# A change to a kernel

A Trainium2 kernel in Tile. Each change is traced through the code before it is run; then its result is given, and at the end why.

## The inputs

From the reference program:

~~~python
D_MODEL = 1024
BATCH = 1
SEQ = 512
DEPTH = 2
PLE_DIM = 256
GRID_W = 64
EPS = 1e-6
ROPE_THETA = 10000.0
HA = 4
DH_A = 64
DV_A = 2 * DH_A
WIDTH_A = HA * DV_A
QBLK = 128
CB = 512
CONV_W = 31
HC = 8
DC = 64
WIDTH_C = HC * DC
NA_KR = 8
NA_KC = 16
D_FF = int(math.ceil(8 * D_MODEL / 3 / 256) * 256)
COLS = [
    HA * 2 * DH_A,
    HA * 2 * DH_A,
    WIDTH_A,
    2 * CB,
    WIDTH_C,
    WIDTH_C,
    WIDTH_C,
    3 * D_MODEL,
]
SPLITS = list(np.cumsum(COLS)[:-1].tolist())
D_IN = int(sum(COLS))
kernel_name = "hybrid_diffattn_conformer_natten_block"
_drawn_inputs = setup_inputs
def setup_inputs(seed: int = 0) -> dict:
    key = jax.random.key(seed)
    ks = iter(jax.random.split(key, 32))
    L, D = DEPTH, D_MODEL
    def nrm(shape, scale):
        return jax.random.normal(next(ks), shape, jnp.float32) * scale
    def gain(shape):
        return 1.0 + nrm(shape, 0.02)
    return {
        "x": nrm((BATCH, SEQ, D), 1.0),
        "p": nrm((DEPTH, BATCH, SEQ, PLE_DIM), 1.0),
        "norm_mix": gain((L, D)),
        "w_in": nrm((L, D, D_IN), D ** -0.5),
        "lam_q1": nrm((L, DH_A), 0.1),
        "lam_k1": nrm((L, DH_A), 0.1),
        "lam_q2": nrm((L, DH_A), 0.1),
        "lam_k2": nrm((L, DH_A), 0.1),
        "subln_g": gain((L, DV_A)),
        "conv_w": nrm((L, CONV_W, 1, CB), CONV_W ** -0.5),
        "conv_b": nrm((L, CB), 0.02),
        "cln_g": gain((L, CB)),
        "cln_b": nrm((L, CB), 0.02),
        "rpb": nrm((L, HC, 2 * NA_KR - 1, 2 * NA_KC - 1), 0.02),
        "w_br_a": nrm((L, WIDTH_A, D), WIDTH_A ** -0.5),
        "w_br_b": nrm((L, CB, D), CB ** -0.5),
        "w_br_c": nrm((L, WIDTH_C, D), WIDTH_C ** -0.5),
        "w_o": nrm((L, D, D), D ** -0.5),
        "norm_ffn": gain((L, D)),
        "w_ffn_gate": nrm((L, D, D_FF), D ** -0.5),
        "w_ffn_up": nrm((L, D, D_FF), D ** -0.5),
        "w_ffn_down": nrm((L, D_FF, D), D_FF ** -0.5),
        "norm_ple": gain((L, D)),
        "w_ple_in": nrm((L, PLE_DIM, D), PLE_DIM ** -0.5),
        "w_ple_gate": nrm((L, D, D), D ** -0.5),
        "norm_final": gain((D,)),
    }
def setup_inputs(seed=0):
    import zlib
    import numpy as np
    out = dict(_drawn_inputs(seed))
    spreads = {}
    factors = {'norm_mix': 2.743,
     'subln_g': 5.781,
     'conv_b': 3.297,
     'cln_g': 5.805,
     'cln_b': 6.187,
     'rpb': 8.0,
     'norm_ffn': 3.454,
     'norm_ple': 8.0,
     'norm_final': 2.804}
    for name, (base, spread) in spreads.items():
        noise = np.random.default_rng([zlib.crc32(name.encode()), seed]).standard_normal(out[name].shape)
        drawn = base * np.exp(spread * noise) if base else spread * noise
        out[name] = __import__('jax').numpy.asarray(drawn.astype(out[name].dtype))
    for name, factor in factors.items():
        out[name] = (out[name] * factor).astype(out[name].dtype)
    return out
~~~

## The kernel

This version passes the check below. Parts that the changes do not touch are left out, as marked.

~~~python
import math
import numpy as np
import concourse.bass as bass
import concourse.bacc as bacc
import concourse.tile as tile
from concourse import mybir
from concourse.bass_utils import run_bass_kernel_spmd
from concourse.masks import make_identity
F32 = mybir.dt.float32
F32R = mybir.dt.float32r
I32 = mybir.dt.int32
AF = mybir.ActivationFunctionType
# ... lines 13 to 16 left out
P = 128
L = 2
S = 512
GW = 64
GR = 8
D = 1024
KD = 8
HA = 4
HC = 8
CB = 512
CONV_W = 31
HALO = CONV_W // 2
# ... lines 29 to 36 left out
PARTS = ((0, 4), (4, 8), (8, 11))
KP = KD // 2
EPS = 1e-6
OFF_QA, OFF_KA, OFF_VA, OFF_GLU = 0, 512, 1024, 1536
# ... lines 41 to 53 left out
class Net:
# ... lines 55 to 57 left out
        self.phase = "pre"
# ... lines 59 to 61 left out
        self.live = []
# ... lines 63 to 74 left out
        ph, self.phase = self.phase, e[2]
# ... lines 76 to 80 left out
        self.phase = ph
    def tick(self):
# ... lines 83 to 86 left out
        if self.queue and max(self.free, self.queue[0][0]) <= self.now:
            _, gen, ph, gap = self.queue.pop(0)
# ... lines 89 to 92 left out
    def later(self, gen, delay, gap):
        self.queue.append((self.now + delay, gen, self.phase, gap))
# ... lines 95 to 97 left out
    def chunk(self):
        self.chunks += 1
        if self.chunks % 4 == 0:
            self.tick()
    def ready(self, fn):
        if self.rb is not None:
            fn()
        else:
            self.wait.append((self.phase, fn))
# ... lines 107 to 109 left out
    def sb(self, tag, shape, dt=F32, bufs=None):
        return self.pool.tile(shape, dt, name=self.nm(tag), tag=tag, bufs=bufs or self.bufs[tag])
    def parts_of(self, tag, shape, n, dt=F32):
        t = self.sb(tag, [P, n, *shape], dt)
        return [t[:, k] for k in range(n)]
    def ps(self, tag, shape=(P, 512), dt=F32):
        return self.psum.tile(list(shape), dt, name=self.nm(tag), tag=tag, bufs=self.pbufs[tag])
    def act(self, out, in_, func, table=None, **kw):
        i = self.nc.scalar.activation(out, in_, func, **kw)
        if table is not None:
            if table != self.act_set:
                self.act_prev, self.act_now, self.act_set = self.act_now, [], table
            for q in self.act_prev:
                self.tc.add_manual_dep(
                    i.ins, q,
                    mybir.DependencyInfo(mybir.DependencyClass.NoSync, mybir.DependencyReason.DATA),
                    reason="table",
                )
            self.act_now.append(i.ins.name)
        return i
    def tt(self, out, a, b, op):
        return self.nc.vector.tensor_tensor(out, a, b, op)
    def stt(self, out, a, s, b, op0, op1):
        return self.nc.vector.scalar_tensor_tensor(out, a, s, b, op0, op1)
    def split(self, hi, lo, src):
        self.act(hi, src, AF.Copy)
        self.tt(lo, src, hi.bitcast(F32), ALU.subtract)
    def weights(self, ap, n):
        with self.tc.high_priority(offset=min(self.w_ahead, self.tc.cur_priority - self.p0)):
            raw = self.sb("wr", [P, 1024])
            hi = self.sb("wh", [P, 1024], F32R)
            lo = self.sb("wl", [P, 1024], F32R)
            self.nc.sync.dma_start(raw[:, :n], ap[:, :n])
            self.split(hi[:, :n], lo[:, :n], raw[:, :n])
        return hi, lo
    def mm3(self, out, wh, wl, ah, al, first, last):
        mm = self.nc.tensor.matmul
        mm(out, wh, ah, start=first, stop=False)
        mm(out, wh, al, start=False, stop=False)
        mm(out, wl, ah, start=False, stop=last)
    def gemm(self, out, ap, acts, first=True, last=True):
        n = len(acts)
        for o in range(0, n, 8):
            c = min(8, n - o)
            wh, wl = self.weights(ap[:, o * P:(o + c) * P], c * P)
# ... lines 155 to 160 left out
    def pair(self, outs, aps, acts):
        n = len(acts)
        ws = [self.weights(ap, n * P) for ap in aps]
        for ks in (range(n - 2), range(n - 2, n)):
# ... lines 165 to 172 left out
        st = self.ps("tr", (P, 4, P))
# ... lines 174 to 213 left out
    def operand(self, x, g, h):
# ... lines 215 to 218 left out
        hi, lo = self.halves(h)
        self.act(hi, x, AF.Copy, scale=g)
        self.stt(lo, x, g, hi.bitcast(F32), ALU.mult, ALU.subtract)
        return h
    def halves(self, h):
        return h if isinstance(h, tuple) else (h[:, 0, :], h[:, 1, :])
# ... lines 225 to 241 left out
        self.bufs = dict(wr=3, wh=3, wl=3, h=8, qk=2, kh=1, v=4, pt=2, y=5, z=5, x=4, t=7, rp=2,
                         e=2, a=3, r=3, ss=1, sm=8, rc=4, b=2, s=8)
        self.bg, self.w_ahead = BG, 400
        self.pbufs = dict(mm=3, sc=2, tr=2, av=1)
        with tc.tile_pool(name="sb", bufs=1) as self.pool, \
                tc.tile_pool(name="ps", bufs=1, space=PSUM) as self.psum, \
# ... lines 248 to 256 left out
    def opening(self):
        nc, a = self.nc, self.a
        self.parts = self.sb("par", [P, PAR], bufs=1)
        self.small()
        mix = slice(0, KD)
        xc = [t for _ in range(KD // 2) for t in self.parts_of("x", [512], 2)]
        nc.sync.dma_start(xc[0], a["xT"][0])
        nc.scalar.dma_start(self.parts[:, mix], a["par"][:, mix])
        self.consts()
        warm = self.ps("av")
        for _ in range(WARM):
# ... lines 268 to 270 left out
        lows = [t for _ in range(2) for t in self.parts_of("qk", [1024], 2, F32R)]
        raws = {"t": [self.sb("t", [P, P]) for _ in range(4)],
                "rp": [t[:, 0:384] for _ in range(2) for t in self.parts_of("rp", [512], 2)],
                "e": [t for _ in range(2) for t in self.parts_of("e", [512], 2)]}
        for m in range(4):
            src = a["w_in"][0, (OFF_GLU + (0 if m % 2 else CB)) // P + m // 2]
            blocks.append((src, self.sb("y", [P, 1024], F32R), lows[m],
                           self.ps("sc" if m == 3 else "mm")))
        self.first = [b[3] for b in blocks]
        h, st = [], []
        self.i, self.phase = 0, "glu"
        for k in range(KD):
            if k > 1:
                nc.sync.dma_start(xc[k], a["xT"][k])
            pieces = {0: (0, P, "t"), 1: (P, 512, "rp"), 4: (512, 1024, "e")}
            if k == 0:
                nc.scalar.dma_start(raws["t"][0], blocks[0][0][:, 0:P])
                nc.scalar.dma_start(xc[1], a["xT"][1])
                nc.scalar.dma_start(self.parts[:, KD:], a["par"][:, KD:])
            h.append(self.operand(xc[k], self.par(0, "mix", k), FIRST[0][k]))
            if k in pieces:
                c0, c1, tag = pieces[k]
                for m, (src, wh, wl, _) in enumerate(blocks):
# ... lines 294 to 296 left out
                    self.split(wh[:, c0:c1], wl[:, c0:c1], raw)
            s = slice(k * P, k * P + P)
            for src, wh, wl, ps in blocks:
                self.mm3(ps, wh[:, s], wl[:, s], *self.halves(h[k]), k == 0, k == KD - 1)
            if k:
                self.sumsq(k - 1, xc[k - 1], st)
            if k == KD - 1:
# ... lines 304 to 308 left out
    def small(self):
# ... lines 310 to 315 left out
        for tag, n in (("lam", 2 * L), ("nlam", L), ("subg", L), ("power", 4)):
            self.sb(tag, [P, n], bufs=1)
        self.sb("gap", [P, GAP], bufs=1)
    def par(self, i, name, k=0):
        off = {"mix": 0, "ffn": 8, "ple": 16, "sub": 24, "cb": 25, "lg": 29, "lb": 33, "cw": 37}
        c = L * PAR_L + k if name == "fin" else i * PAR_L + off[name] + k
        return self.parts[:, c:c + 1]
    def consts(self):
# ... lines 324 to 332 left out
        self.act(self.sb("rc", [P, 1]), self.ones[:, 0:1], AF.Sigmoid, table="sigmoid")
        self.ones_r = self.sb("onesr", [P, P], F32R, bufs=1)
        nc.vector.tensor_copy(self.ones_r, self.ones)
    def lambdas(self):
        nc, a = self.nc, self.a
        lv = self.sb("t", [P, 2, 2 * L * 64])
        nc.sync.dma_start(lv, a["lam"])
        pr = self.sb("t", [P, 2 * L, 64])
        self.tt(pr, lv[:, 0, :].rearrange("p (a b) -> p a b", b=64),
                lv[:, 1, :].rearrange("p (a b) -> p a b", b=64), ALU.mult)
        ls = self.sb("lam", [P, 2 * L], bufs=1)
        nc.vector.tensor_reduce(out=ls, in_=pr, op=ALU.add, axis=AX.X)
        self.act(ls, ls, AF.Exp, table="exp")
        self.nlam = self.sb("nlam", [P, L], bufs=1)
        self.tt(self.nlam, ls[:, 0:L], ls[:, L:2 * L], ALU.subtract)
        self.subg = self.sb("subg", [P, L], bufs=1)
        for i in range(L):
            v = self.nlam[:, i:i + 1]
            nc.vector.tensor_scalar(v, v, lam_init(i), -1.0, ALU.add, ALU.mult)
            nc.vector.tensor_scalar(self.subg[:, i:i + 1], self.par(i, "sub"),
                                    1.0 - lam_init(i), None, ALU.mult)
    def layer(self, i, h, xsrc, xs):
# ... lines 355 to 387 stand in the diff
        self.merge_a(ya, acc)
        conv = self.run(self.conv(cs, yb))
        pairs = self.inputs()
        for m in range(4, KD):
            self.gate_b(gb, m, AF.Sigmoid, "sigmoid")
            for n in ((0, 1), (2,), (3, 4), (5,))[m - 4]:
                self.input_block(pairs, n)
        self.drain(conv)
        mg = self.merge_b(yb, acc, gb)
        x, h = self.w_o(mg, xsrc)
        h = self.ffn(h, x)
        return self.ple(h, x, xs, self.inputs())
    def proj(self, col0, tag="mm"):
        if self.first:
            return self.first.pop(0)
# ... lines 403 to 415 stand in the diff
            pg = self.proj(OFF_GLU + CB + j * P, "sc" if self.i == 0 and j == 2 else "mm")
            def gate(pg=pg, sg=sg):
                self.tt(sg, pg, self.rb, ALU.mult)
                self.act(sg, sg, AF.Sigmoid, table="sigmoid")
            self.ready(gate)
# ... lines 421 to 435 stand in the diff
            c = self.sb("z", [P, 512])
            cs.append(c)
            for d in range(CONV_W):
                w = self.par(self.i, "cw", j * CONV_W + d)
                src = zf[:, d * GR:d * GR + 512]
                if d == 0:
                    yield self.nc.vector.tensor_scalar(c, src, w, self.par(self.i, "cb", j),
                                                       ALU.mult, ALU.add)
                else:
                    yield self.stt(c, src, w, c, ALU.mult, ALU.add)
    def background(self, after, n):
        ph, self.phase = self.phase, "conv"
        for _ in range(n):
            i = next(self.todo, None)
            if i is not None:
                self.tc.add_manual_dep(
# ... lines 452 to 454 left out
        self.phase = ph
    def conv(self, cs, ys):
        self.phase = "conv"
        nc, i = self.nc, self.i
        for _ in self.todo:
# ... lines 460 to 467 left out
        st = []
        for j, c in enumerate(cs):
            self.stt(c, mu, -1.0 / CB, c, ALU.mult, ALU.add)
            self.sumsq(j, c, st)
        def done(col, rb):
            for j, c in enumerate(cs):
                self.tt(c, c, rb, ALU.mult)
                sg = self.sb("t", [P, 512])
                self.act(sg, c, AF.Sigmoid, table="sigmoid",
                         scale=self.par(i, "lg", j), bias=self.par(i, "lb", j))
                self.nc.vector.tensor_scalar(c, c, self.par(i, "lg", j), self.par(i, "lb", j),
                                             ALU.mult, ALU.add)
                if j % 2 == 0:
                    two = self.parts_of("qk", [2, 512], 2, F32R)
                y = two[j % 2]
                self.tt(c, c, sg, ALU.mult)
                self.split(y[:, 0, :], y[:, 1, :], c)
                ys.append(y)
# ... lines 486 to 515 stand in the diff
        k2 = self.sb("x", [P, 2, 512], F32R)
        nats = self.parts_of("kh", [512], 2, F32R)
        for s, off in enumerate((OFF_QC, OFF_KC)):
            ps = self.proj(off + pr * P)
            f = 1.0 if s else 0.125
            nat, low = nats[s], self.sb("t", [P, 512], F32R)
            if pr == 0:
                t = low.bitcast(F32)
                self.stt(t, ps, f, self.rb, ALU.mult, ALU.mult)
                ps, f = t, 1.0
            self.act(nat, ps, AF.Copy, scale=f)
            self.background(self.stt(low, ps, f, nat.bitcast(F32), ALU.mult, ALU.subtract),
                            self.bg["natten"])
            self.stack(nat, low, st4[:, 2 * s:2 * s + 2], k2 if s else None)
# ... lines 530 to 536 stand in the diff
                for u in range(2):
# ... lines 538 to 555 stand in the diff
        head = 2 * pr + u
        b = self.sb("b", [P, 2, NW])
        with self.tc.high_priority(offset=100):
            nc.sync.dma_start(b, self.a["bias"][i, head, half])
        es = []
        m = self.sb("s", [P, 6])
        two = self.sb("e", [P, 2, NW + 64])
        for t in range(2):
            qt = 2 * half + t
            sc = self.ps("sc", (P, NW))
            self.scores(sc, st4, k2, u, slice(qt * P, (qt + 1) * P),
                        slice(KEY0[qt], KEY0[qt] + NW))
            nc.vector.tensor_tensor_reduce(
                out=b[:, t], in0=sc, in1=b[:, t], scale=-1.0, scalar=3.0e38,
                op0=ALU.add, op1=ALU.min, accum_out=m[:, t:t + 1])
            wide = half != t
            e = two[:, t, 0:NW + 64 * wide]
            own = slice(64 * (qt == 1), 64 * (qt == 1) + NW)
            if wide:
                pad = slice(0, 64) if qt == 1 else slice(NW, NW + 64)
                nc.gpsimd.memset(e[:, pad], 0.0)
            self.act(e[:, own], b[:, t], AF.Exp, table="exp", scale=-1.0, bias=m[:, t:t + 1],
                     accum_out=m[:, 2 + t:3 + t])
            es.append((e, e[:, own]))
        nc.vector.reciprocal(m[:, 4:6], m[:, 2:4])
        for t, (_, own) in enumerate(es):
            self.act(own, own, AF.Copy, scale=m[:, 4 + t:5 + t])
        yield 2
        pt = self.ps("tr", (P, 2, 256))
        pt2 = self.ps("tr", (P, P))
        p2 = self.sb("a", [P, P], F32R)
        for t, (e, _) in enumerate(es):
            qt = 2 * half + t
            c0 = 64 * (qt == 2)
            ts = slice(t * P, (t + 1) * P)
            if qt == 2:
                nc.tensor.transpose(pt2, e[:, 0:P], self.ident)
            for c in range(2):
                nc.tensor.transpose(pt[:, c, ts], e[:, c0 + c * P:c0 + (c + 1) * P], self.ident)
            if qt == 1:
                nc.tensor.transpose(pt2, e[:, NW - 64:NW + 64], self.ident)
            if half != t:
                ws = ts
        pp = self.sb("pt", [P, 2, 2, 256], F32R)
        self.split(pp[:, 0], pp[:, 1], pt)
# ... lines 601 to 607 stand in the diff
        hc = u * 256 + (pr % 2) * P
# ... lines 609 to 616 stand in the diff
        self.tt(y[rs, 1, qs], y[rs, 1, qs].bitcast(F32), av[ro], ALU.add)
    def gate_c(self, acc, m):
        self.phase = "gatec"
        ps = self.proj(OFF_G + 2 * D + m * P)
        if m % 2 == 0:
            acc += self.parts_of("x", [512], 2)
        self.background(self.act(acc[m], ps, AF.Copy), self.bg["gatec"])
    def branch_c(self, acc, ys):
        self.phase = "branchc"
        for m in range(KD):
            ps = self.ps("mm")
            self.gemm(ps, self.a["w_br_c"][self.i, m], ys)
            self.background(self.tt(acc[m], acc[m], ps, ALU.mult), self.bg["branchc"])
    def merge_a(self, ys, acc):
        self.phase = "mergea"
        for m in range(KD):
            ps = self.proj(OFF_G + m * P)
            g = self.sb("t", [P, 512])
            self.background(self.act(g, ps, AF.Sigmoid, table="sigmoid"), self.bg["mergea"])
            pb = self.ps("mm")
            self.gemm(pb, self.a["w_br_a"][self.i, m], ys)
            self.tt(g, g, pb, ALU.mult)
            self.background(self.tt(acc[m], acc[m], g, ALU.add), self.bg["mergea2"])
    def gate_b(self, gs, m, func, table):
        self.phase = "gateb"
        ps = self.proj(OFF_G + D + m * P)
        if m % 2 == 0:
            gs += self.parts_of("v", [512], 2)
        self.background(self.act(gs[m], ps, func, table=table), self.bg["gateb"])
    def merge_b(self, ys, acc, gs):
        self.phase = "mergeb"
        out = []
        for m in range(KD):
            pb = self.ps("mm")
            self.gemm(pb, self.a["w_br_b"][self.i, m], ys)
            self.tt(gs[m], gs[m], pb, ALU.mult)
            self.tt(acc[m], acc[m], gs[m], ALU.add)
            mg = self.sb("y" if m < 5 else "v", [P, 2, 512], F32R)
            self.split(mg[:, 0, :], mg[:, 1, :], acc[m])
            out.append(mg)
        return out
    def scores(self, out, st4, k2, u, qs, ks):
        for n, st in enumerate((st4[:, 2 + u], k2[:, u])):
            self.nc.tensor.matmul(out, st4[:, u, qs], st[:, ks], start=n == 0, stop=n == 1)
    def diff_in(self, head, st, ys):
        self.phase = "diff"
        if head == 0:
            st["tabs"] = []
            for t in range(2):
                c = self.sb("r", [P, 512])
                self.nc.sync.dma_start(c, self.a["rope"][t])
                st["tabs"].append(c)
        st4 = self.sb("qk", [P, 4, 512], F32R)
        k2 = self.sb("x", [P, 2, 512], F32R)
        nats = self.parts_of("kh", [512], 2, F32R)
        for s, off in enumerate((OFF_QA, OFF_KA)):
            ps = self.proj(off + head * P)
            raw, rot = self.parts_of("rp", [512], 2)
            self.act(raw, ps, AF.Copy, scale=1.0 if s else 0.125)
            for b in range(4):
                o = b ^ 1
                self.nc.sync.dma_start(rot[32 * b:32 * b + 32], raw[32 * o:32 * o + 32])
            self.background(self.tt(raw, raw, st["tabs"][0], ALU.mult), self.bg["diff"])
            self.tt(rot, rot, st["tabs"][1], ALU.mult)
            self.tt(raw, raw, rot, ALU.add)
            nat, low = nats[s], raw.bitcast(F32R)
            self.split(nat, low, raw)
            self.stack(nat, low, st4[:, 2 * s:2 * s + 2], k2 if s else None)
# ... lines 685 to 693 stand in the diff
        box[qt] = self.probs(st4, k2, qt, box["s0"])
        if t == 0:
            return
        yield 3
        ats = [box[2 * half], box[2 * half + 1]]
        pps = []
        for kp in range(2):
            pt = self.ps("tr", (P, 2, 256))
            for u in range(2):
                for t in range(2):
                    kc = 2 * kp + u
                    nc.tensor.transpose(pt[:, u, t * P:(t + 1) * P],
                                        ats[t][:, kc * P:(kc + 1) * P], self.ident)
            pp = self.sb("pt", [P, 2, 2, 256], F32R)
            self.split(pp[:, 0], pp[:, 1], pt)
            pps.append(pp)
        yield 2
        if half == 0:
            box["av"] = self.ps("av")
        av = box["av"]
# ... lines 714 to 720 stand in the diff
            return
        eps = self.sb("sm", [P, 4])
        self.stt(eps, box["s0"], EPS, box["s0"], ALU.mult, ALU.mult)
        o = self.sb("t", [P, 512])
        sq = self.sb("ss", [P, 512])
        self.act(sq, av, AF.Square)
        self.act(o, av, AF.Copy, scale=self.subg[:, i:i + 1])
        def done(col, bc):
            self.tt(o, o, bc, ALU.mult)
            y = self.sb("y", [P, 2, 512], F32R)
            self.split(y[:, 0, :], y[:, 1, :], o)
            ys.append(y)
        yield from self.norm(sq, P, (1, 2), done, spread=False, eps=eps)
    def probs(self, st4, k2, qt, s0):
        nc, i = self.nc, self.i
        qs = slice(qt * P, (qt + 1) * P)
        m = self.sb("s", [P, 10])
        es = []
        for u in range(2):
            sc = self.ps("sc")
            self.scores(sc, st4, k2, u, qs, slice(0, 512))
            nc.vector.tensor_reduce(out=m[:, u:u + 1], in_=sc, op=ALU.max, axis=AX.X, negate=True)
            e = self.sb("e" if u else "a", [P, 512])
            self.act(e, sc, AF.Exp, table="exp", bias=m[:, u:u + 1],
                     accum_out=m[:, 3:4] if u else s0[:, qt:qt + 1])
            es.append(e)
        nc.vector.reciprocal(m[:, 4:5], m[:, 3:4])
        self.stt(m[:, 5:6], m[:, 4:5], self.nlam[:, i:i + 1], s0[:, qt:qt + 1],
                 ALU.mult, ALU.mult)
        self.stt(es[0], es[1], m[:, 5:6], es[0], ALU.mult, ALU.add)
        return es[0]
    def w_o(self, mg, xsrc):
        self.phase = "wo"
        xs, st = [], []
        ts = [None] * KP
        for m in range(KD):
            if m % 2 == 0:
                two = self.parts_of("x", [512], 2)
            xo = two[m % 2]
            self.nc.sync.dma_start(xo, xsrc[m])
            if m == 0:
                both = [self.ps("mm") for _ in range(2)]
# ... lines 763 to 765 left out
            else:
                ps = self.ps("mm")
                self.gemm(ps, self.a["w_o"][self.i, m], mg)
            self.tt(xo, xo, ps, ALU.add)
            if m == KD - 1:
                self.sumsq(m, xo, st)
            if m % 2 == 0:
                ts[m // 2] = self.halves_in(m // 2, xo)
            else:
                self.halves_out(ts[m // 2], xo)
            if m < KD - 1:
                self.sumsq(m, xo, st)
            xs.append(xo)
        self.main_norm(st[0])
        return xs, [t["out"] for t in ts]
    def halves_in(self, kp, x):
        if kp == 2:
            big = [self.sb("qk", [P, 8, 256], F32R) for _ in range(2)]
            hi, lo = [[(b[:, 0:4], 0, 4), (b[:, 4:7], 4, 7)] for b in big]
        else:
            tag = "v" if kp == 3 else "h"
            four = [self.sb(tag, [P, 4, 256], F32R) for _ in range(4)]
            hi, lo = [[(b[0], 0, 4), (b[1][:, 0:3], 4, 7)] for b in (four[0:2], four[2:4])]
        bases = [self.sb("z", [P, 4, 256]) for _ in range(2)]
        raw = [bases[j // 4][:, j % 4] for j in range(7)]
        other = self.sb("t", [P, 256])
        g = self.par(self.i, "ffn", 2 * kp)
        self.act(raw[0], x[:, 0:256], AF.Copy, scale=g)
        self.act(other, x[:, 256:], AF.Copy, scale=g)
        self.tt(raw[3], raw[0], other, ALU.subtract)
        out = [(h[:, j], l[:, j]) for (h, a, z), (l, _, _) in zip(hi, lo) for j in range(z - a)]
        return dict(kp=kp, bases=bases, raw=raw, other=other, hi=hi, lo=lo, out=out)
    def halves_out(self, t, x):
        raw = t["raw"]
        g = self.par(self.i, "ffn", 2 * t["kp"] + 1)
        self.act(raw[1], x[:, 0:256], AF.Copy, scale=g)
        self.act(raw[6], x[:, 256:], AF.Copy, scale=g)
        self.stt(raw[2], raw[3], -1.0, raw[6], ALU.mult, ALU.subtract)
        self.tt(raw[4], raw[6], t["other"], ALU.subtract)
        self.stt(raw[5], raw[2], -1.0, raw[1], ALU.mult, ALU.subtract)
        for (h, a, z), (l, _, _), b in zip(t["hi"], t["lo"], t["bases"]):
            self.split(h, l, b[:, 0:z - a])
    def parted(self, raw):
        hi = self.sb("wh", [P, 2, KP, P], F32R)
        lo = self.sb("wl", [P, 2, KP, P], F32R)
        raw = raw.rearrange("p (a k c) -> p a k c", a=2, c=P)
        self.follow(self.act(hi, raw, AF.Copy), "act")
        self.follow(self.tt(lo, raw, hi.bitcast(F32), ALU.subtract), "dve")
# ... lines 814 to 833 left out
                        raw[s] = self.sb("rp", [P, 1024])
# ... lines 835 to 891 left out
    def product(self, bank, op, ts, j, kps, first):
        mm = self.nc.tensor.matmul
        hi, lo = op
        for kp in kps:
            th, tl = ts[kp][j]
            for u in range(2):
                begin = first and kp == 0 and u == 0
                for n, (w, t) in enumerate(((hi, th), (hi, tl), (lo, th))):
                    mm(bank[:, u], w[:, u, kp], t, start=begin and n == 0, stop=False,
                       skip_group_check=True)
            self.chunk()
    def down(self, p, mids, done):
        first, end = PARTS[p]
# ... lines 905 to 910 left out
        def prep(m):
            hi, lo = self.sb("wh", [P, 1024], F32R), self.sb("wl", [P, 1024], F32R)
            self.split(hi[:, :n * P], lo[:, :n * P], blocks[m]["raw"][:, :n * P])
            blocks[m]["w"] = hi, lo
        def run(m, ks):
            if 0 in ks:
                blocks[m]["ps"] = self.ps("mm")
            hi, lo = blocks[m]["w"]
# ... lines 919 to 930 left out
    def mid(self, f, g):
# ... lines 932 to 941 left out
        self.phase = "ffn"
        i = self.i
        st, hn, mids, items = [], [], {}, []
# ... lines 945 to 953 left out
        for p, (first, end) in enumerate(PARTS):
# ... lines 955 to 959 left out
        for n, (load, _, _) in enumerate(items):
# ... lines 961 to 970 left out
        for n, (_, _, use) in enumerate(items):
# ... lines 972 to 980 left out
    def inputs(self):
        self.phase = "pin"
        pairs = []
        for k in range(2):
            r = self.sb("t", [P, 512])
            self.nc.sync.dma_start(r, self.a["pT"][self.i, k])
            hi, lo = self.parts_of("e", [512], 2, F32R)
# ... lines 988 to 991 left out
        self.phase = "pin"
        ps = self.ps("sc")
# ... lines 994 to 1002 left out
        self.phase = "ple"
        nc, i = self.nc, self.i
        last = i == L - 1
        hn, st = [], []
# ... lines 1007 to 1011 left out
                pg = self.ps("mm")
            if m == 0:
                nxt = self.ps("mm")
# ... lines 1015 to 1042 left out
        self.main_norm(st[0], (3, 2), x=x)
# ... lines 1044 to 1051 left out
    def final(self, h, x, pairs, hn, most):
        nc, i, mm = self.nc, self.i, self.nc.tensor.matmul
        def side_by_side(src, k0, n):
            raw = self.sb("wr", [P, n, 2, P])
            hi, lo = self.sb("wh", [P, n, 2 * P], F32R), self.sb("wl", [P, n, 2 * P], F32R)
            with self.tc.high_priority(offset=self.w_ahead):
                for b in range(2):
                    nc.sync.dma_start(raw[:, :, b], src[KD - 2 + b][:, k0 * P:(k0 + n) * P]
                                      .rearrange("p (a b) -> p a b", b=P))
                self.split(hi, lo, raw.rearrange("p a b c -> p a (b c)"))
            return [(hi[:, k], lo[:, k]) for k in range(n)]
# ... lines 1063 to 1065 left out
        rows = [self.sb("y", [P, D]) for _ in range(4)]
        def products(out, ws, acts, t, ks):
            ts = slice(t * P, (t + 1) * P)
            for k in ks:
                hi, lo = self.halves(acts[k])
                a, z = k == 0, k == len(acts) - 1
                mm(out, hi[:, ts], ws[k][0], start=a, stop=False)
                mm(out, hi[:, ts], ws[k][1], start=False, stop=False)
                mm(out, lo[:, ts], ws[k][0], start=False, stop=z)
        def turn(tag, src, t):
            o = self.ps(tag, (P, 4, P))
            for u, a in enumerate(src):
                nc.tensor.transpose(o[:, u], a[:, t * P:(t + 1) * P], self.ident)
            return o.rearrange("p a b -> p (a b)")
        def finish(t):
            g = self.sb("t", [P, 256])
            self.act(g, pgs[t], AF.Sigmoid, table="sigmoid", scale=rbs[:, t:t + 1])
            self.tt(g, g, pis[t], ALU.mult)
            v = self.sb("a", [P, 256])
            self.tt(v, g, pair[t][:, 256:], ALU.add)
            q = self.sb("t", [P, 256])
            s = self.sb("s", [P, 1])
            nc.vector.tensor_tensor_reduce(
                out=q, in0=v, in1=v, scale=1.0, scalar=0.0, op0=ALU.mult, op1=ALU.add,
                accum_out=s)
            ms = self.sb("sm", [P, 1])
            self.stt(ms, s, 1.0 / D, part[:, t:t + 1], ALU.mult, ALU.add)
            col = self.sb("rc", [P, 1])
            nc.gpsimd.tensor_tensor(col, ms, self.power[:, 0:1], ALU.pow)
            vs.append(v)
            columns.append(col)
        def store(t):
            col, two = columns[t], pair[t]
            r, out = rows[t], self.a["out"][t * P:(t + 1) * P]
            self.act(r[:, 0:512], low[t], AF.Copy, scale=col)
            nc.scalar.dma_start(out[:, 0:512], r[:, 0:512])
            self.stt(r[:, 768:], vs[t], col, self.gain, ALU.mult, ALU.mult)
            nc.vector.tensor_scalar(r[:, 512:768], two[:, 0:256], col, None, ALU.mult)
            nc.sync.dma_start(out[:, 512:], r[:, 512:])
        pair, low, pgs, vs, columns = [], [], [], [], []
        places = ("av", "mm", "av", "sc")
        def inputs(t):
            pis.append(self.ps("sc", (P, 256)))
            products(pis[t], wi, pairs, t, range(2))
        def chunks(t):
            pair.append(turn("tr", (hn[4], hn[5], x[0], x[1]), t))
        pis = []
        for t in range(4):
            pg = self.ps("mm", (P, 256))
# ... lines 1115 to 1117 left out
            products(pg, wg, h, t, range(4))
            if t == 1:
                chunks(0)
            if t in (1, 2):
                low.append(turn(places[t - 1], hn[0:4], t - 1))
            products(pg, wg, h, t, range(4, 6))
            if t == 1:
                sums = self.ps("mm", (P, 4))
                for c in range(4):
                    mm(sums[:, c:c + 1], most[:, c * P:(c + 1) * P], self.ones[:, 0:1],
                       start=True, stop=True)
                part = self.sb("sm", [P, 4])
                nc.vector.tensor_scalar(part, sums, 1.0 / D, EPS, ALU.mult, ALU.add)
# ... lines 1131 to 1134 left out
            products(pg, wg, h, t, range(6, 8))
            pgs.append(pg)
            if t == 1:
                finish(0)
            if t:
                finish(t)
            if t in (1, 2):
                store(t - 1)
        for t in (2, 3):
            low.append(turn(places[t], hn[0:4], t))
            store(t)
        return None
def _blocks(w):
    k, m = w.shape[-2:]
    lead = w.shape[:-2]
    n = len(lead)
    w = w.reshape(*lead, k // P, P, m // P, P)
# ... lines 1152 to 1159 stand in the diff
def _cols(v):
    v = v.reshape(-1, v.shape[-1])
    return v.reshape(v.shape[0], -1, P).transpose(2, 0, 1).reshape(P, -1)
def _token_order():
    t = np.arange(S)
    return (t % GR) * GW + t // GR
def _rope_tables():
    inv = np.float32(1.0) / (10000.0 ** (np.arange(0, 64, 2) / 64)).astype(np.float32)
    ang = np.arange(S, dtype=np.float32)[:, None] * inv[None, :]
    ang = np.concatenate([ang, ang], axis=-1)
    cos, sin = np.cos(ang), np.sin(ang)
    sin[:, :32] = -sin[:, :32]
    n = _token_order()
    return np.ascontiguousarray(
        np.stack([np.concatenate([c[n].T, c[n].T], axis=0) for c in (cos, sin)])).astype(np.float32)
def _bias_tiles(rpb):
    t = np.arange(S)
    w, r = t // GR, t % GR
    cs = np.clip(w - NA_KC // 2, 0, GW - NA_KC)
    out = np.full((L, HC, 4, P, NW), FILL, dtype=rpb.dtype)
    for qt in range(4):
        q = np.arange(qt * P, (qt + 1) * P)
        k = np.arange(NW) + KEY0[qt]
# ... lines 1183 to 1185 left out
        out[:, :, qt] = np.where(ok, rpb[:, :, np.where(ok, ro, 0), np.where(ok, co, 0)],
                                 out[:, :, qt])
    out = out.reshape(L, HC, 2, 2, P, NW).transpose(0, 1, 2, 4, 3, 5)
    return np.ascontiguousarray(out)
def _layout(v):
    n = _token_order()
    f = {k: np.asarray(a) for k, a in v.items()}
    w_in = f["w_in"]
    par = []
    for i in range(L):
        par += [_cols(f["norm_mix"][i]), _cols(f["norm_ffn"][i]), _cols(f["norm_ple"][i]),
                _cols(f["subln_g"][i]), _cols(f["conv_b"][i]), _cols(f["cln_g"][i]),
                _cols(f["cln_b"][i]),
                f["conv_w"][i, :, 0, :].reshape(CONV_W, 4, P).transpose(2, 1, 0).reshape(P, -1)]
    par.append(_cols(f["norm_final"]))
    lam = np.stack([np.stack([f["lam_q1"], f["lam_q2"]]), np.stack([f["lam_k1"], f["lam_k2"]])])
    gu = np.stack([f["w_ffn_gate"], f["w_ffn_up"]])
    gu = gu.reshape(2, L, KP, 2, P, STEPS, 2, P).transpose(1, 5, 6, 3, 4, 0, 2, 7)
    return {
        "xT": np.ascontiguousarray(f["x"][0][n].T).reshape(KD, P, S),
        "pT": np.ascontiguousarray(f["p"][:, 0][:, n].transpose(0, 2, 1)).reshape(L, 2, P, S),
        "par": np.ascontiguousarray(np.concatenate(par, axis=1)),
        "lam": np.ascontiguousarray(np.broadcast_to(lam.reshape(1, 2, 2 * L * 64), (P, 2, 2 * L * 64))),
# ... lines 1209 to 1211 left out
        "w_va": _vblocks(w_in[:, :, OFF_VA:OFF_VA + 512]),
        "w_vc": _vblocks(_heads(w_in[:, :, OFF_VC:OFF_VC + 512])),
# ... lines 1214 to 1217 left out
        "w_gu": np.ascontiguousarray(gu).reshape(L, STEPS, 2, 2, P, 2 * KP * P),
        **{f"w_fd{p}": _blocks(f["w_ffn_down"][:, 2 * a * P:2 * z * P])
           for p, (a, z) in enumerate(PARTS)},
# ... lines 1221 to 1223 left out
def kernel(**inputs):
# ... lines 1225 to 1232 left out
    o = r.results[0]["out"].reshape(S, D)
    out = np.empty((1, S, D), dtype=o.dtype)
    out[0][_token_order()] = o
    return out
~~~

## The check

Each version is built for the chip and then run in the instruction-level simulator with its race detector on. The run must end, and the outputs must be finite and agree with the reference within bounds. A version can fail by a data race, a semaphore race, a deadlock, NaN or inf, wrong values, a read of memory that it has not written, or a refusal by the build. The simulator fills memory that was never written with NaN and refuses most reads of bytes that still belong to an earlier tile. Tile gives a tile its slot at its first write; tiles of one tag take their slots in the order in which the code first writes them, while other ready work may be reordered; a deadlock over slots is found when the kernel is built. The race detector takes semaphore waits and drains, with what follows from them, as order. Queue order serves between TensorE's matmuls and transposes, except in the row-tile case below; on another engine it does not order a compute instruction's write after an earlier compute instruction's read, whatever the distance. It also counts as data races, when nothing orders them, two engines on one PSUM bank and 32-partition quadrant, reads included; two matmuls from different row tiles of one tiling mode into one bank and quadrant; and two Pool instructions in which different Q7 cores both read or both write the same 16 partitions, the cores being counted from each operand's start partition. A wait on an engine's compute instruction covers its earlier compute instructions. Most reads of SBUF or PSUM bytes last written under another tensor's name are refused, padding included.

## Change 1, to the kernel above

~~~diff
--- before.py
+++ after.py
@@ -355,33 +355,36 @@
         self.i, self.h = i, h
         zs, cs = [], []
         self.todo = self.taps(zs, cs)
-        self.glu(zs)
+        self.glu(zs, range(3))
         if i == 0:
             self.lambdas()
         yc, ya, yb = [], [], []
+        acc, gb = [], []
         sn, sd = {}, {}
         self.natten_in(0, sn, yc)
         self.drain(self.renorm)
         self.h = self.hs
-        self.natten_v(0, sn)
+        self.natten_v(sn)
         self.natten_in(1, sn, yc)
-        self.natten_in(2, sn, yc)
-        self.natten_v(1, sn)
-        self.natten_in(3, sn, yc)
-        acc, gb = [], []
-        self.diff_in(0, sd, ya)
-        self.diff_v(0, sd)
-        self.diff_in(1, sd, ya)
-        self.gate_c(acc, 0)
+        finish = self.glu_last(zs)
+        for pr in range(2, 4):
+            self.natten_in(pr, sn, yc)
+        for m in range(2):
+            self.gate_c(acc, m)
+        for head in range(2):
+            self.diff_in(head, sd, ya)
+        self.diff_v(sd)
         self.diff_in(2, sd, ya)
-        self.diff_v(1, sd)
+        for m in range(2, 4):
+            self.gate_c(acc, m)
         self.diff_in(3, sd, ya)
-        for m in range(1, KD):
+        for m in range(4, KD):
             self.gate_c(acc, m)
         for m in range(2):
             self.gate_b(gb, m, AF.Copy, None)
         for g in acc + gb:
             self.act(g, g, AF.Sigmoid, table="sigmoid")
+        finish()
         self.branch_c(acc, yc)
         for m in range(2, 4):
             self.gate_b(gb, m, AF.Sigmoid, "sigmoid")
@@ -403,13 +406,12 @@
         ps = self.ps(tag)
         self.gemm(ps, self.a["w_in"][self.i, col0 // P], self.h)
         return ps
-    def glu(self, zs):
+    def glu(self, zs, js):
         self.phase = "glu"
-        if not self.first:
+        if 0 in js and not self.first:
             self.first = [self.ps("mm") for _ in range(2)]
             self.pair(self.first, [self.a["w_in"][self.i, (OFF_GLU + o) // P] for o in (CB, 0)], self.h)
-        nc = self.nc
-        for j in range(4):
+        for j in js:
             sg, ta = self.sb("t", [P, 512]), self.sb("t", [P, 512])
             z = self.sb("z", [P, GW + 2 * HALO, GR])
             zs.append(z)
@@ -421,15 +423,31 @@
             pa = self.proj(OFF_GLU + j * P)
             def value(j=j, pa=pa, sg=sg, ta=ta, z=z):
                 self.tt(ta, pa, self.rb, ALU.mult)
-                mid = z[:, HALO:HALO + GW, :]
-                zc = self.tt(mid.rearrange("p a b -> p (a b)"), ta, sg, ALU.mult)
-                nc.vector.memset(z[:, 0:HALO, 0:1], 0.0)
-                nc.vector.memset(z[:, HALO + GW:, GR - 1:GR], 0.0)
-                nc.vector.tensor_copy(z[:, 0:HALO, 1:GR], z[:, GW:GW + HALO, 0:GR - 1])
-                nc.vector.tensor_copy(z[:, HALO + GW:, 0:GR - 1], z[:, HALO:2 * HALO, 1:GR])
+                zc = self.gated(z, ta, sg)
                 if j:
                     self.background(zc, self.bg["glu"])
             self.ready(value)
+    def gated(self, z, a, g):
+        nc = self.nc
+        mid = z[:, HALO:HALO + GW, :]
+        zc = self.tt(mid.rearrange("p a b -> p (a b)"), a, g, ALU.mult)
+        nc.vector.memset(z[:, 0:HALO, 0:1], 0.0)
+        nc.vector.memset(z[:, HALO + GW:, GR - 1:GR], 0.0)
+        nc.vector.tensor_copy(z[:, 0:HALO, 1:GR], z[:, GW:GW + HALO, 0:GR - 1])
+        nc.vector.tensor_copy(z[:, HALO + GW:, 0:GR - 1], z[:, HALO:2 * HALO, 1:GR])
+        return zc
+    def glu_last(self, zs):
+        self.phase = "glu"
+        sg = self.sb("r", [P, 512])
+        z = self.sb("z", [P, GW + 2 * HALO, GR])
+        zs.append(z)
+        mid = z[:, HALO:HALO + GW, :].rearrange("p a b -> p (a b)")
+        for out, off in ((sg, CB), (mid, 0)):
+            self.act(out, self.proj(OFF_GLU + off + 3 * P), AF.Copy)
+        def finish():
+            self.act(sg, sg, AF.Sigmoid, table="sigmoid")
+            self.gated(z, mid, sg)
+        return finish
     def taps(self, zs, cs):
         for j, z in enumerate(zs):
             zf = z.rearrange("p a b -> p (a b)")
@@ -486,30 +504,29 @@
         yield from self.norm(st[0], CB, (3, 1), done)
     def values(self, ap, parts):
         mm = self.nc.tensor.matmul
-        accs = [self.ps("mm", (P, 2, 256)) for _ in range(2)]
-        for o in range(0, KD, 4):
-            wh, wl = self.weights(ap[:, o * 256:(o + 4) * 256], 1024)
-            for k in range(o, o + 4):
-                s = slice((k - o) * 256, (k - o + 1) * 256)
-                for t in range(4):
-                    out = accs[t // 2][:, t % 2, :]
-                    ts = slice(t * P, (t + 1) * P)
-                    mm(out, self.h[k][:, 0, ts], wh[:, s], start=k == 0 and t % 2 == 0,
-                       stop=False, skip_group_check=True)
-                    mm(out, self.h[k][:, 0, ts], wl[:, s], start=False, stop=False,
-                       skip_group_check=True)
-                    mm(out, self.h[k][:, 1, ts], wh[:, s], start=False,
-                       stop=k == KD - 1 and t % 2 == 1, skip_group_check=True)
+        accs = [self.ps("mm") for _ in range(3)] + [self.ps("av")]
+        ws = []
+        def products(t, ks):
+            ts = slice(t * P, (t + 1) * P)
+            for k in ks:
+                wh, wl = ws[k // 2]
+                s = slice(k % 2 * 512, k % 2 * 512 + 512)
+                hi, lo = self.halves(self.h[k])
+                mm(accs[t], hi[:, ts], wh[:, s], start=k == 0, stop=False)
+                mm(accs[t], hi[:, ts], wl[:, s], start=False, stop=False)
+                mm(accs[t], lo[:, ts], wh[:, s], start=False, stop=k == KD - 1)
                 self.chunk()
-                self.chunk()
-        vs = []
-        for acc in accs:
-            v = self.sb("v", [P, 2, 512], F32R)
-            for t in range(2):
-                for hi, lo, a in parts(v[:, t], acc[:, t]):
-                    self.split(hi, lo, a)
-            vs.append(v)
-        return vs
+        for o in range(4):
+            ws.append(self.weights(ap[:, o * 1024:(o + 1) * 1024], 1024))
+        for ks in ((0, 1), (2, 3), (4, 5, 6, 7)):
+            for t in range(4):
+                products(t, ks)
+                if ks[-1] == KD - 1:
+                    v = self.sb("v", [P, 2, 512], F32R)
+                    for hi, lo, a in parts(v, accs[t]):
+                        self.split(hi, lo, a)
+                    accs.append(v)
+        return accs[4:]
     def natten_in(self, pr, st, ys):
         self.phase = "natten"
         st4 = self.sb("qk", [P, 4, 512], F32R)
@@ -530,7 +547,8 @@
         box = {}
         ys.append(self.sb("y", [P, 2, 512], F32R))
         for n in range(4):
-            self.later(self.natten_unit(pr, n // 2, n % 2, st4, k2, st, box, ys[pr]), 5, 1)
+            self.later(self.natten_unit(pr, n // 2, n % 2, st4, k2, st, box, ys[pr]),
+                       5 if pr else 7, 1)
     def stack(self, nat, low, one, two):
         for n, part in enumerate((nat, low)):
             for st, r in ((one, 64 * n), (two, 64 - 64 * n)):
@@ -538,18 +556,21 @@
                     if st is not None:
                         self.nc.sync.dma_start(st[r:r + 64, u].bitcast(F32),
                                                part[64 * u:64 * u + 64].bitcast(F32))
-    def natten_v(self, g, st):
+    def natten_v(self, st):
         self.phase = "natten"
         def parts(v, a):
-            v = v.rearrange("p (u a b c) -> p u a b c", u=2, b=2, c=64)
-            a = a.rearrange("p (u a c) -> p u a c", u=2, c=64)
-            return [(v[:, u, :, u], v[:, u, :, 1 - u], a[:, u]) for u in range(2)]
-        vs = self.values(self.a["w_vc"][self.i, g], parts)
-        vd = self.sb("x", [P, 2, 512], F32R)
-        for n, edge in enumerate((vs[1][0:64, 0], vs[0][64:P, 1])):
-            for o in range(0, P, 64):
-                self.nc.sync.dma_start(vd[o:o + 64, n].bitcast(F32), edge.bitcast(F32))
-        st["v", g] = vs, vd
+            v = v.rearrange("p g (u a b c) -> p u g a b c", u=2, b=2, c=64)
+            a = a.rearrange("p (g u a c) -> p u g a c", g=2, u=2, c=64)
+            return [(v[:, u, :, :, u], v[:, u, :, :, 1 - u], a[:, u]) for u in range(2)]
+        vs = self.values(self.a["w_vc"][self.i], parts)
+        vds = []
+        for g in range(2):
+            vd = self.sb("x", [P, 2, 512], F32R)
+            for n, edge in enumerate((vs[2][0:64, g], vs[1][64:P, g])):
+                for o in range(0, P, 64):
+                    self.nc.sync.dma_start(vd[o:o + 64, n].bitcast(F32), edge.bitcast(F32))
+            vds.append(vd)
+        st["v"] = vs, vds
     def natten_unit(self, pr, half, u, st4, k2, st, box, y):
         nc, i = self.nc, self.i
         mm = nc.tensor.matmul
@@ -601,7 +622,8 @@
         er, eo = (slice(0, 64), slice(64, P))[::1 if half else -1]
         self.split(p2[er], p2[eo], pt2[er])
         yield 2
-        vs, vd = st["v", pr // 2]
+        vs, vds = st["v"]
+        g = pr // 2
         if u == 0:
             box[half] = self.ps("av", (P, 2, 256))
         av = box[half][:, u]
@@ -609,8 +631,8 @@
         cols = slice(hc, hc + P)
         for n in range(2):
             for k in range(2):
-                mm(av, vs[half][:, n, cols], pp[:, k, n], start=n == k == 0, stop=False)
-        mm(av[:, ws], vd[:, half, cols], p2, start=False, stop=True)
+                mm(av, vs[2 * half + n][:, g, cols], pp[:, k, n], start=n == k == 0, stop=False)
+        mm(av[:, ws], vds[g][:, half, cols], p2, start=False, stop=True)
         qs = slice(half * 256, half * 256 + 256)
         rs, ro = (slice(0, 64), slice(64, P))[::-1 if u else 1]
         self.split(y[rs, 0, qs], y[rs, 1, qs], av[rs])
@@ -685,9 +707,11 @@
         box = dict(s0=self.sb("sm", [P, 4]))
         for qt in range(4):
             self.later(self.diff_unit(head, qt, st4, k2, st, box, ys), 6 if head else 7, 2)
-    def diff_v(self, g, st):
+    def diff_v(self, st):
         self.phase = "diff"
-        st["v", g] = self.values(self.a["w_va"][self.i, g], lambda v, a: ((v[:, 0:256], v[:, 256:512], a),))
+        def parts(v, a):
+            return [(v[:, :, 0:256], v[:, :, 256:], a.rearrange("p (g c) -> p g c", g=2))]
+        st["v"] = self.values(self.a["w_va"][self.i], parts)
     def diff_unit(self, head, qt, st4, k2, st, box, ys):
         nc, i = self.nc, self.i
         half, t = qt // 2, qt % 2
@@ -714,7 +738,7 @@
         cs = slice((head % 2) * P, (head % 2) * P + P)
         for kp in range(2):
             for u in range(2):
-                v = st["v", head // 2][kp][:, u].rearrange("p (a b) -> p a b", a=2)
+                v = st["v"][2 * kp + u][:, head // 2].rearrange("p (a b) -> p a b", a=2)
                 self.mm3(av[:, half * 256:half * 256 + 256], v[:, 0, cs], v[:, 1, cs],
                          pps[kp][:, 0, u], pps[kp][:, 1, u], kp * 2 + u == 0, kp * 2 + u == 3)
         if half == 0:
@@ -1152,8 +1176,8 @@
     w = w.transpose(*range(n), n + 2, n + 1, n, n + 3)
     return np.ascontiguousarray(w).reshape(*lead, m // P, P, (k // P) * P)
 def _vblocks(w):
-    w = w.reshape(L, KD, P, 2, 256).transpose(0, 3, 2, 1, 4)
-    return np.ascontiguousarray(w).reshape(L, 2, P, KD * 256)
+    w = w.reshape(L, KD, P, 512).transpose(0, 2, 1, 3)
+    return np.ascontiguousarray(w).reshape(L, P, KD * 512)
 def _heads(w):
     w = w.reshape(L, D, 2, 2, 2, 64).transpose(0, 1, 2, 4, 3, 5)
     return w.reshape(L, D, 512)
~~~

### Trace

1. The hunks in order.
- `layer`: glu for j 0 to 2, one `natten_v`, `glu_last`, a new order of `natten_in`/`gate_c`/`diff_in`, one `diff_v`, and `finish()` after the sigmoids.
- `glu`/`gated`/`glu_last`: tags "r" (sg) and "z"; channel block 3 is copied raw and gated later.
- `values`: four [P,512] accumulators (3 "mm", 1 "av"), four weight pairs, four "v" tiles.
- `natten_in`: start delay 7 for pr 0.
- `natten_v`/`natten_unit`: four vs and two vds (tag "x").
- `diff_v`/`diff_unit`: four v tiles, indexed `2 * kp + u`, `head // 2`.
- `_vblocks`: host layout [L, P, KD*512].

2. Values layout. `_vblocks` puts k-block k at columns k*512. Weight o holds k = 2o and 2o+1, and `ws[k // 2]` with `k % 2 * 512` matches: k=0 uses ws[0] at 0, k=5 uses ws[2] at 512, k=7 uses ws[3] at 512. The 512 columns are g=0 then g=1 of 256, and `parts` splits them "(g u a c)" or "(g c)". For token tile t, old `vs[half][:, n]` is t = 2*half+n, now `vs[2 * half + n][:, g]`. Old edges vs[1][0:64,0] and vs[0][64:,1] are t=2 and t=1, and the new code uses those. Values hold.

3. PSUM groups in `values`. Each accumulator is one full bank with `start=k == 0` once and `stop` at k=7. The Trainium skill's PSUM page says a first-flag clears the whole bank by quadrants; no second group shares the bank. wh/wl have 3 slots and four weights are written; the fourth waits for the t=0..3 products of ks (0,1), which do not need it. This closes.

4. `glu_last`. It runs after `self.h = self.hs`, where pr 1 also drops its `self.rb` factor, so omitting rb is consistent. The raw value goes into mid, then `gated(z, mid, sg)` multiplies in place over the same pattern: one output element per input element. Halo columns are written only in `finish()`. Could taps of j=3 be written before `finish()`? That needs more than 93 background taps before it; BG is left out, so this stays open.

5. Tick arithmetic. `chunk` ticks every fourth call. `values` calls it 4*8=32 times, 8 ticks. The body of `gemm` is partly left out; the old `values` called chunk twice per 12 matmuls of 256 columns, the new one once per 3 matmuls of 512, so a gemm of 8 blocks at the same rate gives 8 chunks, 2 ticks. `tick` starts at most one queued unit: `if self.queue and max(self.free, self.queue[0][0]) <= self.now`. With `self.live` beside `self.queue`, resumed segments are taken to be stepped separately, since one segment per tick would not finish the passing program before `merge_a`.

6. Does a unit read st["v"] too early? With the end of `natten_in(0)` as tick 0, pr 0 starts at 7 and reads v at 7+2+2=11; `natten_v` ends at 8. Closed. The schedule continues: natten_in(1) 12, glu_last 16, natten_in(2) 20, natten_in(3) 24, two gate_c 28, diff_in(0) 32, diff_in(1) 36, diff_v 44. Head 0's first v read is 32+7, second unit +2, then +3 and +2, which is 46. Closed.

7. Can "av" and "v" lock each other in `diff_v`? Its four v tiles need the four natten v slots, and accs[3] holds the one "av" bank that natten outputs need. The pr 3 units are due at 24+5=29 and start at 29 to 32; the last reaches its output at 36. The last new box (half 1, u 0) opens at 35, before accs[3] is first written. Closed by `5 if pr else 7` together with the two `gate_c` calls, on a narrow margin.

8. Which reads now hold the "v" slots later? `v=4`, and diff's four tiles fill all of them. `gate_b(gb, 0)` calls `parts_of("v", [512], 2)`, a ninth v tile per layer, needing a diff tile released. Formerly the first two diff tiles were g 0, done after heads 0 and 1. Now every tile holds both g, and `st["v"][2 * kp + u][:, head // 2]` with kp, u over 0 and 1 reads all four tiles in every half of every head. The earliest release is therefore head 3's half 1, run in unit qt=3 after its `probs`.

9. Are all of head 3's exponentials written before the sigmoids? Diff starts have gap 2. Head 0 is due at 39 and starts at 39, 41, 43, 45; head 1 (due 42) at 47 to 53; head 2 (diff_in(2) ends at 48, due 54) at 55 to 61; head 3 (diff_in(3) ends at 56, due 62) at 63, 65, 67, 69. The emission after diff_v is: diff_in(2) 48, gate_c 2 and 3 52, diff_in(3) 56, gate_c 4 to 7 64, gate_b 0 and 1 68. Then `for g in acc + gb` writes the sigmoids. The unit due at 69 is written inside `branch_c`, after them.

10. What does that order cost? `act` with a new table sets `self.act_prev` to the previous set's instructions and adds a dependency from each. The exponential of head 3, qt 3 thus follows the sigmoid of gb[0]. That sigmoid follows gb[0]'s Copy, which waits for a v slot. The slot waits for qt 3's av products, which need the transposes of `ats[t]`, which need that exponential. The chain is a closed cycle: exponential, gb sigmoid, gb copy, v slot, av product, exponential. Reordering ready work cannot open it, since each edge is a dependency or a slot.

11. Was the old program clear of it? By the same arithmetic diff_in(0) ended at 24, with starts at 31 to 61, and the sigmoids came at 64. From the end of diff_in(0) there were 40 ticks against 37 needed; now there are 36. In addition its gb took a g 0 slot. Both protections are gone.

12. Remaining places. "r" has 3 slots: sg plus two rope tables fill them, and whether `norm` wants another is in lines left out. The "x" slots: acc's last tiles wait for k2 of head 3, whose last reads are score matmuls into "sc", which do not need the late exponentials. The `ys` of natten units are complete by tick 36, before `branch_c`.

13. Weighing. The layout, indices and PSUM flags hold. The first fault by the printed order is the slot cycle of steps 8 to 10, found when the build places slots. It rests on the tick rate of `gemm` and on `free` being now plus gap, lines which are left out, and it misses by one tick; a read of z's halos before `finish()` ranks behind it. The forecast is a deadlock.

Verdict before the run: it deadlocks (chance of passing: 30 in 100).

### Result

The version deadlocked.

~~~text
DeadlockException: Deadlock detected!
Tile diff_y_542_2827 (needed by I-2828, InstActivation from kernel.py::118) is waiting for a slot of tag 'y' of pool 'sb' (bufs=5); all of that tag's slots are held by diff_y_484_2512, natten_y_110_570, natten_y_184_959, natten_y_237_1230, natten_y_261_1380.
Tile ffn_kh_932_4868 (needed by I-4869, InstDMACopy from kernel.py::844) is waiting for a slot of tag 'kh' of pool 'sb' (bufs=1); all of that tag's slots are held by ffn_kh_909_4784.
Tile gatec_x_549_2871 (needed by I-2872, InstActivation from kernel.py::118) is waiting for a slot of tag 'x' of pool 'sb' (bufs=4); all of that tag's slots are held by diff_x_477_2485, gatec_x_276_1448, gatec_x_458_2403, gatec_x_519_2721.
Tile branchc_wh_612_3192 (needed by I-3195, InstActivation from kernel.py::118) is waiting for a slot of tag 'wh' of pool 'sb' (bufs=3); all of that tag's slots are held by branchc_wh_595_3111, branchc_wh_607_3158, gateb_wh_578_3015.
Tile gateb_v_575_3006 (needed by I-3007, InstActivation from kernel.py::118) is waiting for a slot of tag 'v' of pool 'sb' (bufs=4); all of that tag's slots are held by diff_v_404_2095, diff_v_405_2110, diff_v_411_2141, diff_v_416_2172.
Tile gateb_mm_576_3013 (needed by I-3020, InstMatmult from kernel.py::147) is waiting for a slot of tag 'mm' of pool 'ps' (bufs=3); all of that tag's slots are held by gateb_mm_563_2941, gatec_mm_537_2802, gatec_mm_550_2875.
Tile branchc_wr_627_3270 (needed by I-3273, InstDMACopy from kernel.py::142) is waiting for a slot of tag 'wr' of pool 'sb' (bufs=3); all of that tag's slots are held by branchc_wr_611_3191, branchc_wr_615_3212, branchc_wr_623_3249.
If the tiles on a line above must be live at the same time, raise bufs= for their tag or give some of them another tag.
  line 1254, in kernel: with tile.TileContext(nc) as tc:
~~~

## Trying a fix

Steps 8 to 10 found it: gateb_v_575 is gb[0], waiting on diff_v_404, 405, 411 and 416; gatec_x_549 waits behind head 3's diff_x_477. Every head 3 exponential must be written before the gate sigmoids; emptying the queue before gate_b guarantees this without a narrower start delay.

~~~diff
--- before.py
+++ after.py
@@ -381,4 +381,6 @@
         for m in range(4, KD):
             self.gate_c(acc, m)
+        while self.queue:
+            self.tick()
         for m in range(2):
             self.gate_b(gb, m, AF.Copy, None)
~~~

The remaining head 3 units start before gate_b and before any sigmoid, so their exponentials need no gate slot, and the av products can free the v slots. The norm work due by then likewise precedes gate_b's mm tiles. The loop likely relies on tick advancing now, a left-out line. Other risks are the shifted slot orders and early taps of the last z block. A pass is more likely than not. Chance of passing: 73 in 100.

The patched version passed the check.

The run confirms that emptying the queue before `gate_b` removes the deadlock; it was not run on a chip. The loop rested on a left-out line, that `tick` advances `now`, and the run ended. The patch cures the fault and keeps the whole change, but gives up interleaving head 3's remaining starts with the `gate_b` projections. Another tag for the gates in `gate_b` would open the v wait; it would leave the late exponential behind the sigmoids of `acc`.

## Why change 1 failed

The rule: under `act`, an instruction of a new table set follows every table instruction of the set written before it. An exponential written after the gate sigmoids therefore waits for all of them, and so for every slot their gates need. The dependency comes from `add_manual_dep` in `act`, the slot from the shared tag "v". Before the change, the first two diff v tiles ended with head 1, and every head 3 exponential was written before the sigmoids.

On a chip. The build stops while the instructions are being ordered, so no program exists and nothing reaches a chip.

The trace in hindsight. Steps 8 to 10 decided it, and the message shows the v wait as named. The arithmetic of steps 9 and 11 holds: the last unit starts at 69 against sigmoids at 68, and 36 ticks are left where 37 are needed, formerly 40.

The printed names support the guessed tick rate: `diff_y_542_2827` falls in gate_c 6, at ticks 61 and 62, where the model puts head 1's end.

Step 7 is wrong to credit `5 if pr else 7`: the 7 applies to pr 0 alone, and pr 3 is due at 24+5 with or without it. The two `gate_c` calls keep the margin, since without their 4 ticks `diff_v` would begin at 32, before the last natten box opens at 35.

Step 12 closes the x slots with "which do not need the late exponentials", yet `gatec_x_549_2871` was stuck behind `diff_x_477_2485`, so x was part of the jam. No printed line shows which read held that tile.

Steps 5 and 9 rested on left-out lines of `gemm` and `tick`. The doubts of steps 4 and 12 over z's halos and the "r" slots stand in the patched version too, and it passed.

To carry over. When a change merges tiles so that every consumer reads all of them, find the new last reader and check that no later tile of that tag feeds, through a slot or a table-order edge, something that reader waits for. Where background units are paced by ticks, recount whether the last one is still written before the table switch.
